# A change to a kernel

A Trainium2 kernel in raw Bass. Each change is traced through the code before it is run; then its result is given, and at the end why.

## The inputs

From the reference program:

~~~python
D_MODEL = 1024
BATCH = 1
SEQ = 256
DEPTH = 2
ATTN_HEADS = 8
HEAD_DIM = 64
ATTN_WIDTH = ATTN_HEADS * HEAD_DIM
POOL_WINDOWS = (2, 4, 8, 16)
POOL_GROUPS = len(POOL_WINDOWS)
POOL_GROUP_DIM = 64
POOL_WIDTH = POOL_GROUPS * POOL_GROUP_DIM
HGRN_HEADS = 4
HGRN_HEAD_DIM = 64
HGRN_WIDTH = HGRN_HEADS * HGRN_HEAD_DIM
MIX_WIDTH = ATTN_WIDTH + POOL_WIDTH + HGRN_WIDTH
SPLIT_SIZES = (ATTN_WIDTH, ATTN_WIDTH, ATTN_WIDTH, POOL_WIDTH, HGRN_WIDTH, HGRN_WIDTH, HGRN_WIDTH, HGRN_WIDTH)
IN_WIDTH = sum(SPLIT_SIZES)
D_FF = 2816
MOBA_BLOCK = 256
MOBA_TOPK = 3
MOBA_Q_CHUNK = 64
HGRN_CHUNK = 64
ROPE_THETA = 10000.0
EPS = 1e-6
NEG_INF = -1e30
LB_FLOOR = 1e-20
kernel_name = 'hybrid_moba_pool_hgrn2_macaron'
_drawn_inputs = setup_inputs
def setup_inputs(seed: int = 0) -> dict:
    key = jax.random.key(seed)
    ks = jax.random.split(key, 18)
    f32 = jnp.float32
    def normal(k, shape, scale):
        return jax.random.normal(k, shape, f32) * scale
    def gain(k, shape):
        return 1.0 + 0.05 * jax.random.normal(k, shape, f32)
    return {
        'x': normal(ks[0], (BATCH, SEQ, D_MODEL), 1.0),
        'ffn1_norm': gain(ks[1], (DEPTH, D_MODEL)),
        'ffn1_w_gate': normal(ks[2], (DEPTH, D_MODEL, D_FF), D_MODEL ** -0.5),
        'ffn1_w_up': normal(ks[3], (DEPTH, D_MODEL, D_FF), D_MODEL ** -0.5),
        'ffn1_w_down': normal(ks[4], (DEPTH, D_FF, D_MODEL), D_FF ** -0.5),
        'mix_norm': gain(ks[5], (DEPTH, D_MODEL)),
        'w_in': normal(ks[6], (DEPTH, D_MODEL, IN_WIDTH), D_MODEL ** -0.5),
        'q_norm': gain(ks[7], (DEPTH, HEAD_DIM)),
        'k_norm': gain(ks[8], (DEPTH, HEAD_DIM)),
        'pool_w': normal(ks[9], (DEPTH, POOL_GROUPS, POOL_GROUP_DIM, POOL_GROUP_DIM), POOL_GROUP_DIM ** -0.5),
        'pool_scale': gain(ks[10], (DEPTH, POOL_WIDTH)),
        'hgrn_lb': normal(ks[11], (DEPTH, HGRN_WIDTH), 0.5),
        'hgrn_out_norm': gain(ks[12], (DEPTH, HGRN_HEAD_DIM)),
        'w_out': normal(ks[13], (DEPTH, MIX_WIDTH, D_MODEL), MIX_WIDTH ** -0.5),
        'ffn2_norm': gain(ks[14], (DEPTH, D_MODEL)),
        'ffn2_w_gate': normal(ks[15], (DEPTH, D_MODEL, D_FF), D_MODEL ** -0.5),
        'ffn2_w_up': normal(ks[16], (DEPTH, D_MODEL, D_FF), D_MODEL ** -0.5),
        'ffn2_w_down': normal(ks[17], (DEPTH, D_FF, D_MODEL), D_FF ** -0.5),
    }
def setup_inputs(seed=0):
    import zlib
    import numpy as np
    out = dict(_drawn_inputs(seed))
    spreads = {}
    factors = {'q_norm': 7.207, 'k_norm': 7.035, 'hgrn_lb': 2.684, 'hgrn_out_norm': 3.417}
    for name, (base, spread) in spreads.items():
        noise = np.random.default_rng([zlib.crc32(name.encode()), seed]).standard_normal(out[name].shape)
        drawn = base * np.exp(spread * noise) if base else spread * noise
        out[name] = jnp.asarray(drawn.astype(out[name].dtype))
    for name, factor in factors.items():
        out[name] = (out[name] * factor).astype(out[name].dtype)
    return out
~~~

## The kernel

This version passes the check below. Parts that the changes do not touch are left out, as marked.

~~~python
from contextlib import ExitStack
import numpy as np
import concourse.bass as bass
from concourse import mybir
from concourse.alu_op_type import AluOpType as ALU
F32 = mybir.dt.float32
F32R = mybir.dt.float32r
BF16 = mybir.dt.bfloat16
I32 = mybir.dt.int32
U16 = mybir.dt.uint16
ACT = mybir.ActivationFunctionType
AX = mybir.AxisListType.X
P = 128
SEQ, D, DEPTH, FF = 256, 1024, 2, 2816
TILES = SEQ // P
KT = D // P
FT = FF // P
HEADS, HD = 8, 64
ATTN = HEADS * HD
POOL_WINDOWS = (2, 4, 8, 16)
POOL, HGRN, HH = 256, 256, 4
IN_WIDTH = 3 * ATTN + POOL + 4 * HGRN
EPS = 1e-6
NEG = -1e30
# ... lines 25 to 41 left out
QF, IG, QA, KA, VA, UP = range(6)
IN_COLS = [(3 * ATTN + POOL, 512), (3 * ATTN + POOL + 512, 512), (0, 512), (512, 512), (1024, 512), (3 * ATTN, POOL)]
LEVELS = [0, 32, 16, 8, 4, 2, 1, 64, 128]
PACKED = 7
LN_SHIFT = 40
BAND0 = P + 16
GU = 0
TR = 2
DN = 4
class Signal:
    def __init__(self, sem, per_layer, start=0):
        self.sem, self.per, self.start = sem, per_layer, start
    def at(self, l, n):
        return l * self.per + (self.start + n)
# ... lines 56 to 62 left out
def bc(ap, axis, shape):
    return ap.unsqueeze(axis).to_broadcast(shape)
def build(nc, a, out):
    ctx = ExitStack()
    with ctx:
        base = (nc.sbuf_base + 31) // 32 * 32
        cursor = [base]
        def place(name, shape, dt=F32, at=None):
            size = int(np.prod(shape[1:])) * {F32: 4, F32R: 4, BF16: 2, I32: 4}[dt]
            if at is None:
                at = cursor[0]
                cursor[0] += (size + 31) // 32 * 32
            return nc.alloc_sbuf_tensor_at(name, shape, dt, offset=at), at
        raw, _ = place("raw", [P, RAW, UNIT])
        whi, _ = place("whi", [P, 2, BLOCK], F32R)
        wlo, _ = place("wlo", [P, 2, BLOCK], F32R)
        x, _ = place("x", [P, TILES, D])
        xn, xn_at = place("xn", [P, TILES, D])
        hT_hi, _ = place("hT_hi", [P, KT, SEQ], F32R)
# ... lines 82 to 93 stand in the diff
        lbf, _ = place("lbf", [P, DEPTH, 2])
        oml, _ = place("oml", [P, DEPTH, 2])
        lbin, _ = place("lbin", [P, 2, DEPTH, 2])
        lbe, _ = place("lbe", [P, 8])
        halfneg, _ = place("halfneg", [P, 8])
        ss, _ = place("ss", [P, TILES, 2])
        var, _ = place("var", [P, TILES])
        rstd, _ = place("rstd", [P, TILES])
        hss, _ = place("hss", [P, 5, 8])
        hvar, _ = place("hvar", [P, 5, 8])
        hrs, _ = place("hrs", [P, 5, 8])
        scl, _ = place("scl", [P, TILES, 8])
        mx, _ = place("mx", [P, TILES, 8])
        nb, _ = place("nb", [P, TILES, 8])
        rows, _ = place("rows", [P, TILES, 8])
        rinv, _ = place("rinv", [P, TILES, 8])
        arena = cursor[0]
        act_hi, _ = place("act_hi", [P, FT, SEQ], F32R)
        act_lo, _ = place("act_lo", [P, FT, SEQ], F32R)
        ffn_end = cursor[0]
        cursor[0] = arena
        fsig, fsig_at = place("fsig", [P, 2 * SEQ])
        small, _ = place("small", [P, 2 * SEQ])
        key, _ = place("key", [P, 2 * SEQ])
        qry, _ = place("qry", [P, 2 * SEQ])
        pc, _ = place("pc", [P, 2 * SEQ])
        dec, _ = place("dec", [P, 2, 2 * SEQ])
        kl, _ = place("kl", [P, 2, 2 * SEQ])
        ql, _ = place("ql", [P, 2, 2 * SEQ])
        sp, _ = place("sp", [P, 8, 64])
        st, _ = place("st", [P, 8, P])
        s128, _ = place("s128", [P, 4, P])
        ig, _ = place("ig", [P, TILES, 512])
        qk, qk_at = place("qk", [P, 2, TILES, 512])
        rtmp, rtmp_at = place("rtmp", [P, 512])
        vv, _ = place("vv", [P, TILES, 512])
        qkT, _ = place("qkT", [P, 2, 4, SEQ])
        pT, _ = place("pT", [P, 2, 512])
        cursor[0] = max(cursor[0], ffn_end)
        assert cursor[0] <= nc.sbuf_usable_end, cursor[0] - nc.sbuf_usable_end
        qf, _ = place("qf", [P, TILES, 512], at=qk_at)
        p0, _ = place("p0", [P, 8, P], at=fsig_at)
        p1, _ = place("p1", [P, 8, SEQ], at=qk_at)
        dT, _ = place("dT", [P, 2, SEQ], at=rtmp_at)
        gs, _ = place("gs", [P, 2 * SEQ], at=xn_at)
        osq, _ = place("osq", [P, 2 * SEQ], at=xn_at + 2048)
        ya, _ = place("ya", [P, TILES, 512], at=xn_at + 4096)
        un, _ = place("un", [P, TILES, POOL], at=xn_at + 4096)
        ps = ctx.enter_context(nc.psum_tensor("ps", [P, 8, 512], F32))
        def signal(name, per, start=0):
            return Signal(ctx.enter_context(nc.semaphore(name)), per, start)
        consts_in = signal("consts_in", 0)
        lb_in = signal("lb_in", 0)
        x_in = [signal(f"x_in{t}", 0) for t in range(TILES)]
        ident_in = signal("ident_in", 0)
        gain_in = signal("gain_in", 3 * 16)
        raw_in = [signal(f"raw_in{i}", UNITS // RAW * 32) for i in range(RAW)]
        out_done = signal("out_done", 0)
        passed = signal("passed", 0)
        poolw_zero = signal("poolw_zero", 0)
        lb_exp = signal("lb_exp", 0)
        setup_v = signal("setup_v", 0)
        ready_v = signal("ready_v", 0)
        hi_ready = signal("hi_ready", UNITS)
        lo_ready = signal("lo_ready", UNITS, RAW)
        unit_used = signal("unit_used", UNITS, 4)
# ... lines 160 to 175 left out
        proj_out = signal("proj_out", 12)
# ... lines 177 to 182 left out
        pc_ready = signal("pc_ready", 1)
# ... lines 184 to 195 left out
        rope_ready = signal("rope_ready", 4)
        qkT_done = signal("qkT_done", 4)
        qkT_out_a = signal("qkT_out_a", 2)
# ... lines 199 to 205 stand in the diff
        yp_hi = signal("yp_hi", 1)
        yp_lo = signal("yp_lo", 1)
        ho_done = signal("ho_done", 1)
        yh_ready = signal("yh_ready", 1)
        yhT_done = signal("yhT_done", 1)
        yh_hi = signal("yh_hi", 1)
        yh_lo = signal("yh_lo", 1)
        pT_done = signal("pT_done", 3)
        pT_a = signal("pT_a", 3)
        pT_v = signal("pT_v", 3)
        pv_done = signal("pv_done", 3)
# ... lines 217 to 224 left out
        def tok(t):
            return slice(t * P, (t + 1) * P)
        def half(n):
            return slice(n * 512, (n + 1) * 512)
# ... lines 229 to 232 left out
        def load_unit(sp_, l, block, h, src, cols, pair=0):
            u = 2 * block + h
            s = u % RAW
            sp_.wait_ge(lo_ready.sem, l * UNITS + pair * 4 + (u + 1))
            plain_wait(sp_)
            for dst, view in src(raw[:, s, 0:cols]):
                sp_.dma_start(dst, view).then_inc(raw_in[s].sem, 16)
        def split_hi(act, l, block, h, cols=UNIT, pair=0):
# ... lines 241 to 245 left out
            act.activation(whi[:, slot(block), at:at + cols], raw[:, s, 0:cols], ACT.Copy).then_inc(hi_ready.sem, 1)
        def split_lo(dve, l, block, h, cols=UNIT, pair=0):
# ... lines 248 to 251 left out
            dve.tensor_tensor(wlo[:, w, at:at + cols], raw[:, u % RAW, 0:cols],
                              whi[:, w, at:at + cols].bitcast(F32), ALU.subtract).then_inc(lo_ready.sem, 1)
# ... lines 254 to 297 left out
        def norm_rows(dve, chain, l, n, t):
            dve.wait_ge(sq_ready.sem, sq_ready.at(l, 2 * n + t + 1))
            chain.step(dve.tensor_scalar(var[:, t:t + 1], ss[:, t, 0:1], ss[:, t, 1:2], 1.0 / D, ALU.add, ALU.mult))
            dve.tensor_scalar(var[:, t:t + 1], var[:, t:t + 1], EPS, None, ALU.add).then_inc(var_ready.sem, 1)
# ... lines 302 to 304 left out
            dve.scalar_tensor_tensor(xn[:, t, :], x[:, t, :], rstd[:, t:t + 1], gain[:, :], ALU.mult,
                                     ALU.mult).then_inc(xn_ready.sem, 1)
# ... lines 307 to 318 left out
        def bank_view(bank, lo=0, n=512, inner=P):
            return ps[:, bank, lo:lo + n].rearrange("p (j t) -> p j t", t=inner)
        def norm_hi(act, l, n, t, bank):
            for g in range(2):
                act.wait_ge(xT_done.sem, xT_done.at(l, 4 * n + 2 * t + g + 1))
                act.activation(hT_hi[:, 4 * g:4 * g + 4, tok(t)], bank_view(bank + g), ACT.Copy).then_inc(hhi_ready.sem, 1)
        def norm_lo(dve, l, n, t, bank):
            for g in range(2):
                dve.wait_ge(hhi_ready.sem, hhi_ready.at(l, 4 * n + 2 * t + g + 1))
                dve.tensor_tensor(hT_lo[:, 4 * g:4 * g + 4, tok(t)], bank_view(bank + g),
                                  hT_hi[:, 4 * g:4 * g + 4, tok(t)].bitcast(F32), ALU.subtract).then_inc(hlo_ready.sem, 1)
        def add_residual(dve, l, stage_no, t, banks, factor):
# ... lines 331 to 335 left out
            for hf in range(2):
                dve.scalar_tensor_tensor(x[:, t, half(hf)], ps[:, banks[t][hf], :], factor, x[:, t, half(hf)], ALU.mult,
                                         ALU.add).then_inc(resid.sem, 1)
# ... lines 339 to 371 left out
        def chunk_hi(act, l, f, c, t, pair=0):
# ... lines 373 to 375 left out
            act.activation(act_hi[:, bass.ds(first, 2), tok(t)], bank_view(TR + t, 0, CHUNK),
                           ACT.Copy).then_inc(ahi_ready.sem, 1)
        def chunk_product(dve, l, f, c, t, pair=0):
            n = idx(f, c, t)
            dve.wait_ge(gate_ready.sem, l * 4 * CHUNKS + pair * 4 + (n + 1))
            dve.tensor_tensor(xn[:, t, 0:CHUNK], xn[:, t, CHUNK:2 * CHUNK], ps[:, GU + t, CHUNK:2 * CHUNK],
                              ALU.mult).then_inc(prod_ready.sem, 1)
        def chunk_lo(dve, l, f, c, t, pair=0):
# ... lines 384 to 386 left out
            dve.tensor_tensor(act_lo[:, bass.ds(first, 2), tok(t)], bank_view(TR + t, 0, CHUNK),
                              act_hi[:, bass.ds(first, 2), tok(t)].bitcast(F32), ALU.subtract).then_inc(alo_ready.sem, 1)
# ... lines 389 to 470 left out
        def proj_products(pe, l, part, t, between=None):
            block = B_IN + part
            width = IN_COLS[part][1]
            if part >= 3:
                pe.wait_ge(proj_out.sem, proj_out.at(l, 2 * (part - 3) + t + 1))
# ... lines 476 to 492 left out
        def proj_wait(eng, l, part, t):
            if t == 0:
                eng.wait_ge(proj_done.sem, proj_done.at(l, part + 1))
            else:
                eng.wait_ge(unit_used.sem, unit_used.at(l, 2 * (B_IN + part) + 2))
        def head_rows(h):
            return slice(64 * (h % 2), 64 * (h % 2) + 64)
        def level_products(pe, l, v):
# ... lines 501 to 504 left out
            if v == PACKED + 1:
                pe.wait_ge(proj_out.sem, proj_out.at(l, 2 * KA + 2))
            plain_wait(pe)
            for h in range(HH):
                r, hh, bank = head_rows(h), h // 2, (TR if v <= PACKED else 0) + h % 2
                ks = (key if b == 0 else kl[:, v % 2, :])[r, hh * SEQ:(hh + 1) * SEQ]
                qs = (qry if b == 0 else ql[:, v % 2, :])[r, hh * SEQ:(hh + 1) * SEQ]
                if b <= 32:
                    for c in range(4):
                        at = (2 * hh + c // 2) * 64
                        mm = pe.matmul(ps[64 * (c % 2):64 * (c % 2) + 64, bank, at:at + 64], ks[:, c * 64:c * 64 + 64],
                                       qs[:, c * 64:c * 64 + 64], start=True, stop=True)
                elif b == 64:
                    for t in range(TILES):
                        at = (2 * hh + t) * 64
                        mm = pe.matmul(ps[0:64, bank, at:at + 64], ks[:, t * P:t * P + 64], qs[:, t * P + 64:(t + 1) * P],
                                       start=True, stop=True)
                else:
                    mm = pe.matmul(ps[:, bank, hh * P:(hh + 1) * P], ks[:, 0:P], qs[:, P:SEQ], start=True, stop=True)
            mm.then_inc(lev_done.sem, 1)
        def s_bank(t, h):
# ... lines 526 to 528 left out
            return (6 if hh < 2 else 2) + par, (hh % 2) * SEQ
        def mix_tensor(pe, l):
            pe.wait_ge(consts_in.sem, 16 * N_CONSTS)
# ... lines 532 to 534 left out
            def qf_transpose():
                pe.wait_ge(proj_out.sem, proj_out.at(l, 2))
                for which in (1, 0):
                    for ft in range(2):
                        for t in range(TILES):
                            mm = pe.transpose(ps[:, TR + which, ft * SEQ + t * P:ft * SEQ + (t + 1) * P],
# ... lines 541 to 544 left out
            for part in (QA, KA, VA, UP):
                for t in range(TILES):
                    proj_products(pe, l, part, t)
                    level_products(pe, l, 2 * (part - QA) + t)
            level_products(pe, l, 8)
            for w in range(2):
                for t in range(TILES):
                    bank = (2, 3, 0, 1)[2 * w + t]
                    pe.wait_ge(rope_ready.sem, rope_ready.at(l, 2 * w + t + 1))
                    if t == 0:
                        pe.wait_ge(lev_out_a.sem, lev_out_a.at(l, w + 1))
# ... lines 556 to 571 stand in the diff
            pe.wait_ge(st_ready.sem, st_ready.at(l, 2))
            for t in range(TILES):
                for h in range(HH):
                    o = ps[:, 1, t * 256 + h * 64:t * 256 + (h + 1) * 64]
                    mm = pe.matmul(o, st[:, 4 * (h % 2) + 2 * (h // 2) + t, :], ig[:, t, h * 64:(h + 1) * 64], start=True,
                                   stop=t == 0)
                    if t == 1:
# ... lines 579 to 613 stand in the diff
            probs_transpose(pe, l, 2)
            y_transpose(pe, l, 0)
            probs_values(pe, l, 2)
            pe.wait_ge(ya_lo.sem, ya_lo.at(l, 1))
            out_products(pe, l, 1, 0, (0,))
            y_transpose(pe, l, 1)
            out_products(pe, l, 1, 0, (1,)).then_inc(dn_done.sem, 1)
            pe.wait_ge(ya_lo.sem, ya_lo.at(l, 2))
            out_products(pe, l, 1, 1, between=lambda: norm_transpose(pe, l, 2, 0, 4))
# ... lines 623 to 626 left out
        def probs_transpose(pe, l, n):
            if n > 0:
                pe.wait_ge(pT_a.sem, pT_a.at(l, n))
                pe.wait_ge(pT_v.sem, pT_v.at(l, n))
            for j in range(8):
                h, kt = batch(n, j)
                src = p0[:, h, :] if n == 0 else p1[:, h, kt * P:(kt + 1) * P]
                mm = pe.transpose(ps[:, 4 + j // 4, (j % 4) * P:(j % 4 + 1) * P], src, ident[:, :])
            mm.then_inc(pT_done.sem, 1)
        def probs_values(pe, l, n):
            pe.wait_ge(pT_a.sem, pT_a.at(l, n + 1))
            pe.wait_ge(pT_v.sem, pT_v.at(l, n + 1))
            for h in (range(8) if n == 0 else range(4 * (n - 1), 4 * n)):
                tiles = 1 if n == 0 else 2
                for kt in range(tiles):
                    j = h if n == 0 else h - 4 * (n - 1) + 4 * kt
                    mm = pe.matmul(ps[:, min(n, 1), h * HD:(h + 1) * HD], pT[:, j // 4, (j % 4) * P:(j % 4 + 1) * P],
                                   vv[:, kt, h * HD:(h + 1) * HD], start=kt == 0, stop=kt == tiles - 1)
            mm.then_inc(pv_done.sem, 1)
# ... lines 646 to 650 left out
        def out_products(pe, l, j, t, halves=(0, 1), between=None):
            block = B_OUT + j
            for h in halves:
                if t == 0:
                    unit_ready(pe, l, block, h)
                for k in range(2):
                    if between and (h, k) == (1, 1):
                        between()
                    at = 2 * h + k
                    kt = at + (4 if j == 0 else 0)
                    mm = products(pe, [ps[:, DN_MIX[t][n], :] for n in range(2)], hT_hi[:, kt, tok(t)],
                                  hT_lo[:, kt, tok(t)], slot(block), [at * D, at * D + 512], j == 0 and at == 0,
                                  j == 1 and at == 3)
                if t == 1:
                    mm.then_inc(unit_used.sem, 1)
            return mm
# ... lines 667 to 669 left out
        def proj_copy(act, l, part, t, dst):
            proj_wait(act, l, part, t)
            act.activation(dst, ps[:, PROJ[part][t], 0:IN_COLS[part][1]], ACT.Copy).then_inc(proj_out.sem, 1)
# ... lines 673 to 677 left out
        def mix_scalar(act, l):
# ... lines 679 to 684 left out
            act.activation(fsig[:, :], ps[:, TR + 1, :], ACT.Sigmoid).then_inc(sig_ready.sem, 1)
# ... lines 686 to 688 left out
            act.wait_ge(proj_out.sem, proj_out.at(l, 4))
# ... lines 690 to 692 left out
            act.activation(fsig[:, :], fsig[:, :], ACT.Ln).then_inc(ln_ready.sem, 1)
# ... lines 694 to 696 left out
            for part in (QA, KA, VA, UP):
                for t in range(TILES):
                    v = 2 * (part - QA) + t
                    if part in (QA, KA):
                        proj_wait(act, l, part, t)
# ... lines 702 to 704 left out
                        act.activation(osq[:, :], ps[:, PROJ[part][t], :], ACT.Square).then_inc(hsq_ready.sem, 1)
                        proj_copy(act, l, part, t, qk[:, part - QA, t, :])
                    elif part == VA:
                        proj_copy(act, l, part, t, vv[:, t, :])
                    else:
                        proj_copy(act, l, part, t, un[:, t, :])
                    if v + 2 <= PACKED + 1:
                        level_decay(act, l, v + 2)
                    if part < UP:
                        split_hi(act, l, B_IN + part + 2, t, unit_cols(B_IN + part + 2))
            act.wait_ge(clear_done.sem, clear_done.at(l, 1))
            act.wait_ge(lev_done.sem, lev_done.at(l, 8))
            act.activation(st[0:64, :, 64:P].rearrange("p (b n) t -> p b n t", b=2),
                           ps[0:64, TR:TR + 2, 0:256].rearrange("p b (n t) -> p b n t", t=64),
                           ACT.Copy).then_inc(lev_out_a.sem, 1)
            act.wait_ge(lev_done.sem, lev_done.at(l, 9))
            act.activation(s128[:, :, :].rearrange("p (b n) t -> p b (n t)", b=2), ps[:, 0:2, 0:256],
                           ACT.Copy).then_inc(lev_out_a.sem, 1)
            for w in range(2):
                act.wait_ge(qkT_done.sem, qkT_done.at(l, 2 * w + 1))
                act.activation(qkT[:, w, :, tok(0)], bank_view((2, 0)[w]), ACT.Copy).then_inc(qkT_out_a.sem, 1)
            def softmax_exp(t, heads):
                for h in heads:
                    bank, at = s_bank(t, h)
                    keys = (t + 1) * P
# ... lines 730 to 756 stand in the diff
            probs_out(1)
            probs_out(2)
            for t in range(TILES):
                act.wait_ge(yaT_done.sem, yaT_done.at(l, t + 1))
                act.activation(hT_hi[:, 0:4, tok(t)], bank_view(t), ACT.Copy).then_inc(ya_hi.sem, 1)
        def mix_vector(dve, chain, l):
            dve.wait_ge(consts_in.sem, 16 * N_CONSTS)
# ... lines 764 to 766 left out
            for ft in range(2):
                cols = slice(ft * SEQ, (ft + 1) * SEQ)
                ins = dve.tensor_scalar(fsig[:, cols], fsig[:, cols], oml_now[:, ft:ft + 1], lbf_now[:, ft:ft + 1],
                                        ALU.mult, ALU.add)
            chain.step(ins)
            chain.step(dve.tensor_scalar(small[:, :], fsig[:, :], 2.0 ** -32, None, ALU.is_lt))
            chain.step(dve.tensor_scalar(dec[:, 0, :], small[:, :], 2.0 ** LN_SHIFT - 1.0, 1.0, ALU.mult, ALU.add))
            dve.tensor_tensor(fsig[:, :], fsig[:, :], dec[:, 0, :], ALU.mult).then_inc(f_ready.sem, 1)
            dve.wait_ge(sig_ready.sem, sig_ready.at(l, 2))
            for ft in range(2):
                cols = slice(ft * SEQ, (ft + 1) * SEQ)
                dve.tensor_scalar(key[:, cols], key[:, cols], oml_now[:, ft:ft + 1], None, ALU.mult)
            dve.scalar_tensor_tensor(qry[:, :], ps[:, TR, :], HD ** -0.5, qry[:, :], ALU.mult,
                                     ALU.mult).then_inc(kq_ready.sem, 1)
# ... lines 781 to 787 stand in the diff
                dve.wait_ge(lev_done.sem, lev_done.at(l, v + 1))
                plain_wait(dve)
                for par in range(2):
                    ins = dve.copy_predicated(sp[:, 4 * par:4 * par + 4, :], bc(levmask[:, v, :], 1, [P, 4, 64]),
                                              bank_view(TR + par, 0, 256, 64))
                ins.then_inc(lev_out.sem, 1)
            def level_factors(v):
                b = LEVELS[v]
                dve.wait_ge(dec_ready.sem, dec_ready.at(l, v))
                if v >= 3:
                    dve.wait_ge(lev_done.sem, lev_done.at(l, v - 1))
                fl, fr = level_halves(dec[:, v % 2, :], b)
                dve.scalar_tensor_tensor(level_halves(kl[:, v % 2, :], b)[0], fl, 1.0, level_halves(key[:, :], b)[0],
                                         ALU.min, ALU.mult)
                dve.scalar_tensor_tensor(level_halves(ql[:, v % 2, :], b)[1], fr, 1.0, level_halves(qry[:, :], b)[1],
                                         ALU.min, ALU.mult).then_inc(kq_ready.sem, 1)
            def head_squares(n):
                nh = 8
                dve.wait_ge(hsq_ready.sem, hsq_ready.at(l, n + 1))
                dve.tensor_reduce(hss[:, n, 0:nh], osq[:, :].rearrange("p (h d) -> p h d", d=HD), AX,
                                  ALU.add).then_inc(hsum_done.sem, 1)
# ... lines 809 to 822 stand in the diff
                dve.wait_ge(qkT_done.sem, qkT_done.at(l, 2 * w + 2))
                dve.tensor_copy(qkT[:, w, :, tok(1)], bank_view((3, 1)[w])).then_inc(qkT_out_v.sem, 1)
            for t in range(TILES):
                dve.wait_ge(hrs_ready.sem, hrs_ready.at(l, t + 1))
                dve.tensor_scalar(scl[:, t, :], hrs[:, t, :], HD ** -0.5, None, ALU.mult)
            def softmax_bias(n):
                t, heads = (0, slice(0, 8)) if n == 0 else (1, slice(4 * n - 4, 4 * n))
                dve.wait_ge(s_done.sem, s_done.at(l, n + 1))
                keys = (t + 1) * P
                for par in range(2):
                    first = heads.start + par
                    dve_in = bank_view(s_bank(t, first)[0], 0, 512, keys)
                    ins = dve.tensor_reduce(mx[:, t, first:heads.stop:2], dve_in, AX, ALU.max)
                chain.step(ins)
                dve.scalar_tensor_tensor(nb[:, t, heads], mx[:, t, heads], -1.0, scl[:, t, heads], ALU.mult,
# ... lines 838 to 868 stand in the diff
                                  bc(rinv[:, t, :], 2, [P, 8, HD]), ALU.mult).then_inc(ya_ready.sem, 1)
            def attention_lo(t):
                dve.wait_ge(ya_hi.sem, ya_hi.at(l, t + 1))
                dve.tensor_tensor(hT_lo[:, 0:4, tok(t)], bank_view(t), hT_hi[:, 0:4, tok(t)].bitcast(F32),
                                  ALU.subtract).then_inc(ya_lo.sem, 1)
            attention_rows(0)
            split_block(split_lo, dve, l, B_OUT + 1)
            probs_out(1)
            probs_out(2)
# ... lines 878 to 880 left out
        def mix_pool(pool, chain, l):
# ... lines 882 to 890 left out
            chain.step(pool.tensor_tensor(g3, g3, ig[:, :, 256:512], ALU.mult))
            gh = gs[:, :].rearrange("p (h d) -> p h d", d=HD)
            pool.tensor_tensor(gh, gh, rgain[:, bass.ds(l, 1), 4, :].to_broadcast([P, 8, HD]), ALU.mult).then_inc(gate_done.sem, 1)
            pool.wait_ge(pc_ready.sem, pc_ready.at(l, 1))
            def level_difference(v):
# ... lines 896 to 898 left out
                src = pc[:, :].rearrange("p (n j) -> p n j", j=2 * b)
                dst = dec[:, v % 2, :].rearrange("p (n j) -> p n j", j=2 * b)
                if b < P:
                    ref = src[:, :, b - 1:b].to_broadcast([P, 2 * SEQ // (2 * b), 2 * b])
                    pool.tensor_tensor(dst, src, ref, ALU.subtract).then_inc(dif_ready.sem, 1)
                else:
                    ref = src[:, :, b - 1:b].to_broadcast([P, 2, b])
                    pool.tensor_tensor(dst[:, :, 0:b], src[:, :, 0:b], ref, ALU.subtract)
                    pool.tensor_copy(dst[:, :, b:2 * b], src[:, :, b:2 * b]).then_inc(dif_ready.sem, 1)
# ... lines 908 to 910 left out
            def rotate(w, t):
                part = QA + w
                head_rstd(2 * w + t)
                pool.wait_ge(proj_out.sem, proj_out.at(l, 2 * part + t + 1))
# ... lines 915 to 924 left out
                pool.tensor_tensor(z, z, tmp, ALU.add).then_inc(rope_ready.sem, 1)
# ... lines 926 to 938 left out
            pool.wait_ge(lev_out.sem, lev_out.at(l, PACKED))
            pool.wait_ge(dif_ready.sem, dif_ready.at(l, 8))
            for c in range(2):
# ... lines 942 to 944 left out
                r = slice(64 * c, 64 * c + 64)
# ... lines 946 to 948 left out
        oml_now, _ = place("oml_now", [P, 2], at=None)
        lbf_now, _ = place("lbf_now", [P, 2])
        pscale_now, _ = place("pscale_now", [P, 2])
        rope_now, _ = place("rope_now", [P, TILES, 4, HD])
        pool_now, _ = place("pool_now", [P, 2, P])
        assert cursor[0] <= nc.sbuf_usable_end, cursor[0] - nc.sbuf_usable_end
        layer_ready = signal("layer_ready", 4)
        poolw_in = signal("poolw_in", 4 * 16)
        def layer_tables(pool, l):
            pool.wait_ge(consts_in.sem, 16 * N_CONSTS)
# ... lines 959 to 961 left out
            for dst, src in ((oml_now, oml), (lbf_now, lbf), (pscale_now, lbin[:, 1])):
                pool.tensor_copy(dst[:, :], src[:, bass.ds(l, 1), :].rearrange("p o c -> p (o c)")).then_inc(
                    layer_ready.sem, 1)
            for k in range(4):
                for t in range(TILES):
                    ins = pool.tensor_tensor(rope_now[:, t, k, :], trig[:, t, k % 2, :],
                                             rgain[:, bass.ds(l, 1), k, :].rearrange("p o d -> p (o d)"), ALU.mult)
            ins.then_inc(layer_ready.sem, 1)
            pool.wait_ge(layer_ready.sem, layer_ready.at(l, 4))
            for g in range(4):
                r = slice(64 * (g % 2), 64 * (g % 2) + 64)
                pool.dma_start(pool_now[r, g // 2, r],
                               a["pool_w"][bass.ds(l, 1), g].rearrange("o c e -> (o c) e")).then_inc(poolw_in.sem, 16)
# ... lines 975 to 980 stand in the diff
                    sp_.dma_start(ident[:, :], a["c_ident"]).then_inc(ident_in.sem, 16)
            def load_gain(l, n, name):
                if n > 0:
                    sp_.wait_ge(xn_ready.sem, xn_ready.at(l, 2 * n))
                plain_wait(sp_)
                src = a[name][bass.ds(l, 1), :]
                sp_.dma_start(gain[:, :], src.to_broadcast([P, D])).then_inc(gain_in.sem, 16)
            def gate_up(l, f, c, h, pair=0):
                wg, wu = (("ffn1_w_gate", "ffn1_w_up"), ("ffn2_w_gate", "ffn2_w_up"))[f]
                def src(dst):
                    d = dst.rearrange("p (k g c) -> p k g c", k=4, g=2)
# ... lines 992 to 995 left out
            def rows_of(l, name, first, per, width, col=0):
                def src(dst):
                    d = dst.rearrange("p (k c) -> p k c", k=per)
# ... lines 999 to 1006 left out
            def load_ffn(l, f):
                b0, bd = (B_FFN1, B_FFN2)[f], (B_DOWN1, B_DOWN2)[f]
                for h in range(2):
                    load_unit(sp_, l, b0, h, gate_up(l, f, 0, h), UNIT)
                with chunk_pairs(sp_) as i:
                    for e in range(2):
                        for h in range(2):
                            load_unit(sp_, l, b0 + 1 + e, h, gate_up(l, f, 1 + e, h, i), UNIT, i)
# ... lines 1015 to 1017 left out
                for j in range(DOWN):
                    cols = unit_cols(bd + j)
                    per = cols // D
                    for h in range(2):
                        load_unit(sp_, l, bd + j, h, rows_of(l, name, (4 * j + h * per) * P, per, D), cols)
            with sp_.Fori(0, DEPTH) as l:
                sp_.wait_ge(xn_ready.sem, xn_ready.at(l, 0))
                load_gain(l, 0, "ffn1_norm")
                load_ffn(l, 0)
                for part, (col, width) in enumerate(IN_COLS):
                    for h in range(2):
                        load_unit(sp_, l, B_IN + part, h, rows_of(l, "w_in", h * 512, 4, width, col), 4 * width)
                load_gain(l, 2, "ffn2_norm")
                for j in range(2):
                    for h in range(2):
                        load_unit(sp_, l, B_OUT + j, h, rows_of(l, "w_out", (512 if j == 0 else 0) + h * 256, 2, D), UNIT)
                load_ffn(l, 1)
            for t in range(TILES):
                sp_.wait_ge(resid.sem, 12 + (DEPTH - 1) * 12 + 8 + 2 * t + 2)
                sp_.dma_start(out[0, tok(t), :], x[:, t, :]).then_inc(out_done.sem, 16)
            sp_.wait_ge(out_done.sem, 32)
        @block.gpsimd
        def _(pool):
            pool.memset(halfneg[:, :], -0.5)
# ... lines 1042 to 1054 stand in the diff
            with pool.Fori(0, DEPTH) as l:
                chain = Chain(pchain, pool, l)
                for n in range(3):
                    for t in range(TILES):
# ... lines 1059 to 1080 left out
        @block.vector
        def _(dve):
            dve.sem_inc(lo_ready.sem, RAW)
            dve.sem_inc(prod_ready.sem, 2)
            dve.sem_inc(alo_ready.sem, 2)
            dve.sem_inc(xn_ready.sem, 6)
            dve.wait_ge(lb_in.sem, 16)
            vsteps = [0]
            def link(ins):
                vsteps[0] += 1
                ins.then_inc(setup_v.sem, 1)
                dve.wait_ge(setup_v.sem, vsteps[0])
            link(dve.tensor_tensor(lbe[:, 4:6], lbin[:, 0, 0, :], lbin[:, 0, 1, :], ALU.max))
            dve.tensor_tensor(lbe[:, 0:2], lbin[:, 0, 0, :], lbe[:, 4:6], ALU.subtract)
            link(dve.tensor_tensor(lbe[:, 2:4], lbin[:, 0, 1, :], lbe[:, 4:6], ALU.subtract))
            dve.sem_inc(lb_exp.sem, 1)
            dve.wait_ge(lb_exp.sem, 2)
            link(dve.tensor_tensor(lbe[:, 4:6], lbe[:, 0:2], lbe[:, 2:4], ALU.add))
            link(dve.reciprocal(lbe[:, 6:8], lbe[:, 4:6]))
            link(dve.tensor_tensor(lbt[:, 1, :], lbe[:, 0:2], lbe[:, 6:8], ALU.mult))
            link(dve.tensor_scalar(lbf[:, :, :], lbt[:, :, :], LB_FLOOR, None, ALU.max))
            link(dve.tensor_scalar(oml[:, :, :], lbt[:, :, :], -1.0, 1.0, ALU.mult, ALU.add))
# ... lines 1103 to 1121 left out
        def _(pe):
            pe.sem_inc(unit_used.sem, 4)
            pe.wait_ge(ident_in.sem, 16)
            with pe.Fori(0, DEPTH) as l:
                norm_transpose(pe, l, 0, 0, TR)
                ffn_tensor(pe, l, 0)
                mix_tensor(pe, l)
# ... lines 1129 to 1136 stand in the diff
    tok = np.arange(SEQ)
    inv = THETA ** (-np.arange(HD // 2, dtype=np.float32) / np.float32(HD // 2))
    ang = (tok.astype(np.float32)[:, None] * inv[None, :].astype(np.float32)).astype(np.float32)
    cos, sin = np.cos(ang), np.sin(ang)
    trig = np.stack([np.concatenate([cos, cos], 1), np.concatenate([-sin, sin], 1)], 1)
    trig = trig.reshape(TILES, P, 2, HD).transpose(1, 0, 2, 3).astype(np.float32)
    s, t = np.arange(64)[:, None], np.arange(64)[None, :]
    levels = []
    for b in LEVELS[:PACKED]:
# ... lines 1146 to 1150 left out
    levels = np.tile(np.stack(levels, 1).astype(np.int32), (2, 1, 1))
    band = np.zeros((len(POOL_WINDOWS), SEQ, SEQ), np.float64)
    for g, w in enumerate(POOL_WINDOWS):
        for q in range(SEQ):
            lo = max(0, q + 1 - w)
            band[g, lo:q + 1, q] = 1.0 / min(q + 1, w)
            band[g, q, q] -= 1.0
    keep = (np.arange(2 * SEQ) % P != 0)
# ... lines 1159 to 1171 stand in the diff
    swapped = [np.concatenate([g[:, HD // 2:], g[:, :HD // 2]], 1) for g in (q, k)]
    gains = np.stack([q, swapped[0], k, swapped[1], o], 1)[None]
    rows = np.stack([arrays.pop(name) for name in ("hgrn_lb", "pool_scale")])
    rows = rows.reshape(2, DEPTH, 2, P).transpose(3, 0, 1, 2)
    return {"head_gains": np.ascontiguousarray(gains), "feature_rows": np.ascontiguousarray(rows)}
def kernel(**inputs):
# ... lines 1178 to 1180 left out
    arrays = {name: np.ascontiguousarray(v) for name, v in inputs.items()}
    arrays.update(constants())
    arrays.update(small_operands(arrays))
    args = {name: nc.dram_tensor(name, v.shape, mybir.dt.from_np(v.dtype), kind="ExternalInput").ap()
            for name, v in arrays.items()}
    out = nc.dram_tensor("out", (1, SEQ, D), F32, kind="ExternalOutput").ap()
    build(nc, args, out)
    return run_bass_kernel_spmd(nc, [arrays], core_ids=[0]).results[0]["out"]
~~~

## The check

Each version is built for the chip and then run in the instruction-level simulator with its race detector on. The run must end, and the outputs must be finite and agree with the reference within bounds. A version can fail by a data race, a semaphore race, a deadlock, NaN or inf, wrong values, a read of memory that it has not written, or a refusal by the build. The simulator fills memory that was never written with NaN and refuses most reads of bytes that still belong to an earlier tile.

## Change 1, to the kernel above

~~~diff
--- before.py
+++ after.py
@@ -82,12 +82,11 @@
         hT_lo, _ = place("hT_lo", [P, KT, SEQ], F32R)
         gain, _ = place("gain", [P, D])
         ident, _ = place("ident", [P, P])
-        ident16, _ = place("ident16", [P, P], BF16)
-        causal16, _ = place("causal16", [P, P], BF16)
+        bits, _ = place("bits", [P, 2 * P + 2 * SEQ], BF16)
+        ident16, causal16, scan_keep = bits[:, 0:P], bits[:, P:2 * P], bits[:, 2 * P:]
         levmask, _ = place("levmask", [P, PACKED, 64], I32)
-        scan_keep, _ = place("scan_keep", [P, 2 * SEQ], BF16)
-        band0, _ = place("band0", [P, 4, BAND0])
-        band1, _ = place("band1", [P, 4, P])
+        bands, _ = place("bands", [P, 4, BAND0 + P])
+        band0, band1 = bands[:, :, 0:BAND0], bands[:, :, BAND0:]
         trig, _ = place("trig", [P, TILES, 2, HD])
         rgain, _ = place("rgain", [P, DEPTH, 5, HD])
         lbt, _ = place("lbt", [P, DEPTH, 2])
@@ -199,7 +198,7 @@
         qkT_out_v = signal("qkT_out_v", 2)
         s_done = signal("s_done", 3)
         nb_ready = signal("nb_ready", 3)
-        exp_done = signal("exp_done", 3)
+        exp_done = signal("exp_done", 4)
         dT_done = signal("dT_done", 1)
         dT_out = signal("dT_out", 1)
         yp_done = signal("yp_done", 1)
@@ -556,16 +555,24 @@
                     for j in range(4):
                         mm = pe.transpose(ps[:, bank, j * P:(j + 1) * P], qk[:, w, t, j * P:(j + 1) * P], ident[:, :])
                     mm.then_inc(qkT_done.sem, 1)
+            pe.wait_ge(proj_out.sem, proj_out.at(l, 12))
+            for g in range(4):
+                rows_ = slice(64 * (g % 2), 64 * (g % 2) + 64)
+                at = (g // 2) * SEQ
+                pe.matmul(ps[rows_, 6, at:at + BAND0], un[:, 0, g * 64:(g + 1) * 64], band0[:, g, :], start=g < 2,
+                          stop=False, skip_group_check=True)
+                mm = pe.matmul(ps[rows_, 6, at + P:at + SEQ], un[:, 1, g * 64:(g + 1) * 64], band1[:, g, :], start=False,
+                               stop=True, skip_group_check=True)
+            mm.then_inc(dT_done.sem, 1)
             pe.wait_ge(qkT_out_a.sem, qkT_out_a.at(l, 2))
             pe.wait_ge(qkT_out_v.sem, qkT_out_v.at(l, 2))
-            pe.wait_ge(proj_out.sem, proj_out.at(l, 12))
             def scores(t, heads):
                 keys = (t + 1) * P
                 for h in heads:
                     bank, at = s_bank(t, h)
                     pe.matmul(ps[:, bank, at:at + keys], qkT[head_rows(h), 0, h // 2, tok(t)],
                               qkT[head_rows(h), 1, h // 2, 0:keys], start=True, stop=True)
-                    mm = pe.matmul(ps[:, bank, at + t * P:at + keys], ident16[:, :], causal16[:, :], start=False, stop=True,
+                    mm = pe.matmul(ps[:, bank, at + t * P:at + keys], ident16, causal16, start=False, stop=True,
                                    skip_group_check=True)
                 mm.then_inc(s_done.sem, 1)
             scores(0, range(HEADS))
@@ -579,35 +586,28 @@
                         mm = pe.matmul(o, s128[:, 2 * (h % 2) + h // 2, :], ig[:, 0, h * 64:(h + 1) * 64], start=False,
                                        stop=True)
             mm.then_inc(ho_done.sem, 1)
-            for g in range(4):
-                rows_ = slice(64 * (g % 2), 64 * (g % 2) + 64)
-                at = (g // 2) * SEQ
-                pe.matmul(ps[rows_, 0, at:at + BAND0], un[:, 0, g * 64:(g + 1) * 64], band0[:, g, :], start=g < 2,
-                          stop=False, skip_group_check=True)
-                mm = pe.matmul(ps[rows_, 0, at + P:at + SEQ], un[:, 1, g * 64:(g + 1) * 64], band1[:, g, :], start=False,
-                               stop=True, skip_group_check=True)
-            mm.then_inc(dT_done.sem, 1)
+            pe.wait_ge(dT_out.sem, dT_out.at(l, 1))
             scores(1, range(0, 4))
+            scores(1, range(4, HEADS))
+            pe.wait_ge(poolw_in.sem, poolw_in.at(l, 4 * 16))
+            for g2 in range(2):
+                mm = pe.matmul(ps[:, 0, g2 * SEQ:(g2 + 1) * SEQ], pool_now[:, g2, :], dT[:, g2, :], start=True, stop=True)
+            mm.then_inc(yp_done.sem, 1)
+            pe.wait_ge(exp_done.sem, exp_done.at(l, 2))
+            probs_transpose(pe, l, 0)
             pe.wait_ge(yh_ready.sem, yh_ready.at(l, 1))
             for ft in range(2):
                 for t in range(TILES):
                     mm = pe.transpose(ps[:, 1, ft * SEQ + t * P:ft * SEQ + (t + 1) * P],
                                       osq[:, t * 256 + ft * P:t * 256 + (ft + 1) * P], ident[:, :])
             mm.then_inc(yhT_done.sem, 1)
-            pe.wait_ge(dT_out.sem, dT_out.at(l, 1))
-            pe.wait_ge(poolw_in.sem, poolw_in.at(l, 4 * 16))
-            for g2 in range(2):
-                mm = pe.matmul(ps[:, 0, g2 * SEQ:(g2 + 1) * SEQ], pool_now[:, g2, :], dT[:, g2, :], start=True, stop=True)
-            mm.then_inc(yp_done.sem, 1)
-            scores(1, range(4, HEADS))
-            pe.wait_ge(exp_done.sem, exp_done.at(l, 1))
-            probs_transpose(pe, l, 0)
             pe.wait_ge(yp_lo.sem, yp_lo.at(l, 1))
-            pe.wait_ge(yh_lo.sem, yh_lo.at(l, 1))
-            pe.wait_ge(exp_done.sem, exp_done.at(l, 2))
-            out_products(pe, l, 0, 0)
             probs_values(pe, l, 0)
             pe.wait_ge(exp_done.sem, exp_done.at(l, 3))
+            out_products(pe, l, 0, 0, (0,))
+            pe.wait_ge(yh_lo.sem, yh_lo.at(l, 1))
+            out_products(pe, l, 0, 0, (1,))
+            pe.wait_ge(exp_done.sem, exp_done.at(l, 4))
             probs_transpose(pe, l, 1)
             out_products(pe, l, 0, 1)
             probs_values(pe, l, 1)
@@ -730,27 +730,28 @@
                     ins = act.activation((p0, p1)[t][:, h, :], ps[:, bank, at:at + keys], ACT.Exp, bias=nb[:, t, h:h + 1],
                                          scale=scl[:, t, h:h + 1], accum_out=rows[:, t, h:h + 1])
                 ins.then_inc(exp_done.sem, 1)
+            act.wait_ge(dT_done.sem, dT_done.at(l, 1))
+            act.activation(dT[:, :, :].rearrange("p g t -> p (g t)"), ps[:, 6, :], ACT.Copy).then_inc(dT_out.sem, 1)
             act.wait_ge(nb_ready.sem, nb_ready.at(l, 1))
-            softmax_exp(0, range(8))
+            softmax_exp(0, range(0, 4))
             act.wait_ge(ho_done.sem, ho_done.at(l, 1))
             act.activation(osq[:, :], ps[:, 1, :], ACT.Square).then_inc(hsq_ready.sem, 1)
-            act.wait_ge(dT_done.sem, dT_done.at(l, 1))
-            act.activation(dT[:, :, :].rearrange("p g t -> p (g t)"), ps[:, 0, :], ACT.Copy).then_inc(dT_out.sem, 1)
-            act.wait_ge(yhT_done.sem, yhT_done.at(l, 1))
-            act.activation(hT_hi[:, 6:8, :].rearrange("p g t -> p (g t)"), ps[:, 1, :], ACT.Copy).then_inc(yh_hi.sem, 1)
+            softmax_exp(0, range(4, 8))
             act.wait_ge(nb_ready.sem, nb_ready.at(l, 2))
             softmax_exp(1, range(0, 4))
+            def probs_out(n):
+                act.wait_ge(pT_done.sem, pT_done.at(l, n + 1))
+                if n > 0:
+                    act.wait_ge(pv_done.sem, pv_done.at(l, n))
+                act.activation(pT[:, 0, :], ps[:, 4, :], ACT.Copy).then_inc(pT_a.sem, 1)
             act.wait_ge(yp_done.sem, yp_done.at(l, 1))
             for g in range(2):
                 ins = act.activation(hT_hi[:, 4 + g, :], ps[:, 0, g * SEQ:(g + 1) * SEQ], ACT.Copy,
                                      scale=pscale_now[:, g:g + 1])
             ins.then_inc(yp_hi.sem, 1)
-            def probs_out(n):
-                act.wait_ge(pT_done.sem, pT_done.at(l, n + 1))
-                if n > 0:
-                    act.wait_ge(pv_done.sem, pv_done.at(l, n))
-                act.activation(pT[:, 0, :], ps[:, 4, :], ACT.Copy).then_inc(pT_a.sem, 1)
             probs_out(0)
+            act.wait_ge(yhT_done.sem, yhT_done.at(l, 1))
+            act.activation(hT_hi[:, 6:8, :].rearrange("p g t -> p (g t)"), ps[:, 1, :], ACT.Copy).then_inc(yh_hi.sem, 1)
             act.wait_ge(nb_ready.sem, nb_ready.at(l, 3))
             softmax_exp(1, range(4, 8))
             split_block(split_hi, act, l, B_OUT + 1)
@@ -781,7 +782,7 @@
             dve.wait_ge(ln_ready.sem, ln_ready.at(l, 1))
             chain.step(dve.scalar_tensor_tensor(fsig[:, :], small[:, :], -LN_SHIFT * float(np.log(2.0)), fsig[:, :],
                                                 ALU.mult, ALU.add))
-            dve.tensor_tensor_scan(pc[:, :], scan_keep[:, :], fsig[:, :], 0.0, ALU.mult, ALU.add).then_inc(pc_ready.sem, 1)
+            dve.tensor_tensor_scan(pc[:, :], scan_keep, fsig[:, :], 0.0, ALU.mult, ALU.add).then_inc(pc_ready.sem, 1)
             split_block(split_lo, dve, l, B_IN + 3)
             dve.wait_ge(clear_done.sem, clear_done.at(l, 1))
             def level_take(v):
@@ -809,14 +810,15 @@
                 dve.wait_ge(hsum_done.sem, hsum_done.at(l, n + 1))
                 dve.tensor_scalar(hvar[:, n, 0:nh], hss[:, n, 0:nh], 1.0 / HD, EPS, ALU.mult,
                                   ALU.add).then_inc(hvar_ready.sem, 1)
+            level_factors(1)
             for part in (QA, KA, VA, UP):
                 for t in range(TILES):
                     v = 2 * (part - QA) + t
-                    if v > 0:
-                        level_take(v - 1)
-                    level_factors(v + 1)
                     if part in (QA, KA):
-                        head_squares(2 * (part - QA) + t)
+                        head_squares(v)
+                    if v < PACKED:
+                        level_take(v)
+                        level_factors(v + 2)
                     if part < UP:
                         split_lo(dve, l, B_IN + part + 2, t, unit_cols(B_IN + part + 2))
             for w in range(2):
@@ -838,31 +840,31 @@
                                          ALU.mult).then_inc(nb_ready.sem, 1)
             softmax_bias(0)
             head_squares(4)
+            softmax_bias(1)
             dve.wait_ge(hrs_ready.sem, hrs_ready.at(l, 5))
             dve.wait_ge(gate_done.sem, gate_done.at(l, 1))
             hv = "p (h d) -> p h d"
             chain.step(dve.tensor_tensor(osq[:, :].rearrange(hv, d=HD), ps[:, 1, :].rearrange(hv, d=HD),
                                          bc(hrs[:, 4, :], 2, [P, 8, HD]), ALU.mult))
             dve.tensor_tensor(osq[:, :], osq[:, :], gs[:, :], ALU.mult).then_inc(yh_ready.sem, 1)
-            softmax_bias(1)
-            dve.wait_ge(yh_hi.sem, yh_hi.at(l, 1))
-            dve.tensor_tensor(hT_lo[:, 6:8, :].rearrange("p g t -> p (g t)"), ps[:, 1, :],
-                              hT_hi[:, 6:8, :].rearrange("p g t -> p (g t)").bitcast(F32),
-                              ALU.subtract).then_inc(yh_lo.sem, 1)
+            def probs_out(n):
+                dve.wait_ge(pT_done.sem, pT_done.at(l, n + 1))
+                if n > 0:
+                    dve.wait_ge(pv_done.sem, pv_done.at(l, n))
+                dve.tensor_copy(pT[:, 1, :], ps[:, 5, :]).then_inc(pT_v.sem, 1)
             dve.wait_ge(yp_hi.sem, yp_hi.at(l, 1))
             for g in range(2):
                 ins = dve.scalar_tensor_tensor(hT_lo[:, 4 + g, :], ps[:, 0, g * SEQ:(g + 1) * SEQ], pscale_now[:, g:g + 1],
                                                hT_hi[:, 4 + g, :].bitcast(F32), ALU.mult, ALU.subtract)
             ins.then_inc(yp_lo.sem, 1)
+            probs_out(0)
+            dve.wait_ge(yh_hi.sem, yh_hi.at(l, 1))
+            dve.tensor_tensor(hT_lo[:, 6:8, :].rearrange("p g t -> p (g t)"), ps[:, 1, :],
+                              hT_hi[:, 6:8, :].rearrange("p g t -> p (g t)").bitcast(F32),
+                              ALU.subtract).then_inc(yh_lo.sem, 1)
             softmax_bias(2)
-            def probs_out(n):
-                dve.wait_ge(pT_done.sem, pT_done.at(l, n + 1))
-                if n > 0:
-                    dve.wait_ge(pv_done.sem, pv_done.at(l, n))
-                dve.tensor_copy(pT[:, 1, :], ps[:, 5, :]).then_inc(pT_v.sem, 1)
-            probs_out(0)
             def attention_rows(t):
-                dve.wait_ge(exp_done.sem, exp_done.at(l, 1 + 2 * t))
+                dve.wait_ge(exp_done.sem, exp_done.at(l, 2 + 2 * t))
                 chain.step(dve.reciprocal(rinv[:, t, :], rows[:, t, :]))
                 dve.wait_ge(pv_done.sem, pv_done.at(l, 1 + 2 * t))
                 dve.tensor_tensor(ya[:, t, :].rearrange(hv, d=HD), ps[:, t, :].rearrange(hv, d=HD),
@@ -975,6 +977,7 @@
         block = ctx.enter_context(nc.Block())
         @block.sync
         def _(sp_):
+            sp_.dma_start(lbin[:, :, :, :], a["feature_rows"]).then_inc(lb_in.sem, 16)
             for t in range(TILES):
                 sp_.dma_start(x[:, t, :], a["x"][0, tok(t), :]).then_inc(x_in[t].sem, 16)
                 if t == 0:
@@ -1042,13 +1045,11 @@
             pool.memset(pool_now[:, :, :], 0.0)
             pool.memset(lbt[:, :, :], 0.0).then_inc(poolw_zero.sem, 1)
             pool.wait_ge(poolw_zero.sem, 1)
-            pool.dma_start(lbin[:, :, :, :], a["feature_rows"]).then_inc(lb_in.sem, 16)
             pool.dma_start(rgain[:, :, :, :], a["head_gains"].to_broadcast([P, DEPTH, 5, HD])).then_inc(consts_in.sem, 16)
-            for dst, name in ((trig, "c_trig"), (levmask, "c_levels"), (ident16, "c_ident16"), (causal16, "c_causal"),
-                              (scan_keep, "c_keep"), (band0, "c_band0"), (band1, "c_band1")):
-                idx_ = tuple(slice(None) for _ in a[name].shape)
-                dst = dst[idx_].bitcast(U16) if name in BITS16 else dst[idx_]
-                pool.dma_start(dst, a[name]).then_inc(consts_in.sem, 16)
+            pool.dma_start(trig[:, :, :, :], a["c_trig"]).then_inc(consts_in.sem, 16)
+            pool.dma_start(levmask[:, :, :], a["c_levels"]).then_inc(consts_in.sem, 16)
+            pool.dma_start(bits[:, :].bitcast(U16), a["c_bits"]).then_inc(consts_in.sem, 16)
+            pool.dma_start(bands[:, :, :], a["c_bands"]).then_inc(consts_in.sem, 16)
             for t in range(TILES):
                 pool.wait_ge(x_in[t].sem, 16)
                 pool.sem_inc(resid.sem, 8 + 2 if t == 0 else 2)
@@ -1129,8 +1130,7 @@
                 ffn_tensor(pe, l, 1)
 V_STEPS = 16
 P_STEPS = 11
-BITS16 = ("c_ident16", "c_causal", "c_keep")
-N_CONSTS = 8
+N_CONSTS = 5
 def constants():
     def bits16(table):
         return (np.ascontiguousarray(table, dtype=np.float32).view(np.uint32) >> 16).astype(np.uint16)
@@ -1159,13 +1159,10 @@
     q, k = np.arange(P)[:, None], np.arange(P)[None, :]
     return {
         "c_ident": np.eye(P, dtype=np.float32),
-        "c_ident16": bits16(np.eye(P)),
-        "c_causal": bits16(np.where(k <= q, 0.0, NEG)),
+        "c_bits": bits16(np.concatenate([np.eye(P), np.where(k <= q, 0.0, NEG), np.broadcast_to(keep, (P, 2 * SEQ))], 1)),
         "c_trig": trig,
         "c_levels": levels,
-        "c_keep": bits16(np.broadcast_to(keep, (P, 2 * SEQ))),
-        "c_band0": np.ascontiguousarray(band[:, :P, :BAND0].transpose(1, 0, 2)).astype(np.float32),
-        "c_band1": np.ascontiguousarray(band[:, P:, P:].transpose(1, 0, 2)).astype(np.float32),
+        "c_bands": np.concatenate([band[:, :P, :BAND0], band[:, P:, P:]], 2).transpose(1, 0, 2).astype(np.float32, order="C"),
     }
 def small_operands(arrays):
     q, k, o = (arrays.pop(name) for name in ("q_norm", "k_norm", "hgrn_out_norm"))
~~~

### Trace

1. The hunks in order.
 - Tables: `ident16`, `causal16` and `scan_keep` become slices of `bits`; `band0` and `band1` become slices of `bands`.
 - `exp_done` goes from 3 to 4 per layer.
 - TensorE: the pool matmuls move from bank 0 to bank 6, before `scores(0)`. The later scores, yp, probs transpose, yh transpose and out products are reordered, and `out_products(pe, l, 0, 0)` is split by half.
 - ScalarE: the `dT` copy is earlier and from bank 6, the t=0 exponentials are split in two, and `yh_hi` comes after `probs_out(0)`.
 - VectorE: `scan_keep` loses its index, the level loop is reordered, `softmax_bias(1)` is earlier, yh_lo comes after `probs_out(0)`, and `attention_rows` waits 2+2t.
 - DMA: `lbin` moves to the sync queue and there are five constant loads.
 - Host: `N_CONSTS = 5`, `c_bits`, `c_bands`.

2. Packed tables. `bits` is 768 bf16 = 1536 B; the old three are 256+256+1024 = 1536 B. `bands` is 4·272·4 = 4352 B; the old two are 2304+2048 = 4352 B. All are multiples of 32, so growth is 0. On the host, eye (128), causal (128) and keep (512) concatenate to [128, 768], in the order of the slices; bool keep promotes to float before `bits16`. `c_bands` joins [4,128,144] and [4,128,128] on axis 2, giving [128,4,272] after the transpose; `order="C"` makes it contiguous. Slices at 0:144 and 144: match. Each operand keeps its partition dimension, a unit step inside and element alignment. It closes.

3. Do the constant waits reach the right total? The increments are rgain, trig, levels, bits and bands: 5·16 = 80. TensorE, VectorE and GpSimd wait on `16 * N_CONSTS` = 80, the full total. `BITS16` has no printed use left.

4. `lbin` on sync. One DMA gives 16 on `lb_in`; VectorE waits `lb_in.sem, 16` before its first read. The old DMA also counted only on `lb_in`, never on `consts_in`. Whatever ordered the GpSimd read of `lbin[:, 1]` rests on `lb_in` or on VectorE's setup, neither of which depends on the issuing queue; lines 959 to 961 are left out. The preceding GpSimd memsets name other tensors.

5. Is bank 6 free when the pool matmuls write it? `pe.wait_ge(proj_out.sem, proj_out.at(l, 12))` now stands before them. All twelve projection copies run on ScalarE, and the `Square` reads of the same banks precede their copies in its FIFO queue. The level products use 2, 3 and 0, 1. The transposes just before write 2, 3, 0, 1. Bank 6 has no other reader open.
 Flags: g=0 and g=1 have `start=True` on rows 0-63 and 64-127, clearing the whole bank for those quadrants. g=2 and g=3 write columns 256 on with bits clear, so they overwrite. The band1 matmul at `at + P` adds on the 16 columns band0 covered and overwrites the remaining 112. This agrees with the PSUM page of the Trainium skill on zero regions.

6. `dT` shares bytes with `rtmp`, and is now written earlier. Could GpSimd's rotate still be using it? TensorE waits `rope_ready.at(l, 2 * w + t + 1)`, reaching 4 before the last transposes. That increment sits on `tensor_tensor(z, z, tmp, ALU.add)`, the final operation of each rotate. Then `dT_done` orders ScalarE. The chain is rope_ready 4, TensorE, dT_done 1, copy. It closes for the printed users.
 `un` starts at xn+4096, as does `ya`; `ya` is written after `pv_done` 1, behind the pool matmuls in TensorE order.

7. Next writers of banks 6 and 7: `scores(1, range(0, 4))`. `s_bank` gives 6+par for heads 0-3 and 2+par for 4-7. The wait `dT_out.at(l, 1)` precedes them. `scores(0)` uses an unprinted branch, but it is issued between: could it hit bank 6? In the old order heads 0-3 of tile 1 wrote banks 6 and 7 before any wait on the t=0 exponentials, so a passing t=0 layout cannot live there. The transposes into 4 and 5 wait exactly for those exponentials, which fits 4 and 5. Heads 4-7 write banks 2 and 3, whose q transposes were evacuated under `qkT_out_a` 2 and `qkT_out_v` 2.

8. Banks 0 and 1. yp writes bank 0 after the k transpose there was copied (`qkT_out_a` 2) and after `dT_out`. `probs_values(0)` overwrites bank 0 after `yp_lo`, which follows ScalarE's `yp_hi`. Bank 1: ho is read by `Square`, then by the multiply that leads to `yh_ready`; the yh transposes wait for it. `probs_values(1)` writes bank 1 after `yh_lo`, which follows `yh_hi`. Every pair is ordered.

9. `exp_done` values per layer: 1 = tile 0 heads 0-3, 2 = tile 0 heads 4-7, 3 = tile 1 heads 0-3, 4 = the last. `probs_transpose(0)` waits 2, so all of `p0` is written and banks 4 and 5 are read. `out_products(.., (0,))` waits 3, which frees 6 and 7, where the old code waited for the same event as 2. `probs_transpose(1)` waits 4, as old 3. `attention_rows(0)` waits 2 and `attention_rows(1)` waits 4. Layer 1 adds 4 through `per`, and four calls make four increments.

10. Split out products. Half 0 reads kt 4 and 5 after `yp_lo`; half 1 reads 6 and 7 after `yh_lo`. `at == 0` starts once, in half 0; half 1 accumulates in the same banks with nothing started there between. `unit_ready` is called for each h.

11. Cycle search in the tail. ScalarE: dT, exp 1, Square, exp 2, nb 2, exp 3, yp_hi, probs_out(0), yh_hi, nb 3, exp 4. VectorE: nb 1, squares(4), nb 2, yh_ready, yp_lo, probs_out(0), yh_lo, nb 3, attention_rows(0). TensorE: dT_done, s 1, ho, s 2, s 3, yp, pT 1, yhT, pv 1, out products.
 `softmax_bias(1)` needs s 2, which needs `dT_out`, issued before any nb wait. `dT_done` needs only copies and ropes already behind. `yp_hi` needs yp, issued before the exp_done 2 wait. pT 1 needs exp 2; `yhT` needs `yh_ready`, which does not wait on yp. nb 3 needs s 3, already issued, and yh_lo. exp 4 follows; TensorE reaches that wait after everything it depends on. `attention_rows(0)` needs pv 1, which needs both `probs_out(0)` copies, already ahead in both queues. No cycle.

12. VectorE level loop. Old sequence: f1, s0, split0, t0, f2, s1, split1, t1, f3. New: f1, s0, t0, f2, split0, s1, t1, f3, split1. Only the splits move after take and factors. Does this stall TensorE? At v=0, take(0) needs level product 0; f2 needs `dec_ready` 2, made by ScalarE at v=0 before its split_hi. split0 fills block B_IN+4, read first at v=4. At v=3, take(3) needs `lev_done` 4 with KA, whose weights were split before the loop. At v=6, take(6) and f8; at v=7 nothing. Takes cover 0..6 and factors 1..8, as before. The buffer wait `lev_done.at(l, v - 1)` still guards `kl` and `ql`: f8 waits 7, past level 6. The GpSimd interleaving is left out, but its inputs from squares, takes and factors come in the old relative order.

13. `osq`: head_squares(4) reads it after `hsq_ready` 5. The multiply writing it follows `hrs_ready` 5, which depends on that sum, and TensorE transposes after `yh_ready`. Moving bias(1) between writes only `mx` and `nb`. Chain step counts stay the same: one per bias, one for yh, two rows.

14. No fault stands. The riskiest new access is the pool result in bank 6 with its early copy into `dT` over `rtmp`; `proj_out.at(l, 12)`, `rope_ready` 4 and `dT_out.at(l, 1)` close it. The residual risk is in left-out lines: `s_bank` for tile 0, GpSimd's order, and other users of the renamed tables. The forecast is that it passes.

Verdict before the run: it passes the check (chance of passing: 90 in 100).

### Result

The version failed with a data race.

~~~text
RaceCondition: Single-core race (core 0)
WRITE(lbt_63) without proper synchronization with prior op WRITE(lbt_63) which is Pool instruction #7, but this WRITE is only synchronized with Pool instructions through #4.
Prior Instruction I-752 :  PL Memset out=[dt.float32@lbt_63_set:[[4, 128], [1, 4]]] mode=Const constant=0  update:S[poolw_zero]++1
Current Instruction I-1844 : DVE TensorTensor wait:S[setup_v]>=4 out=[dt.float32@lbt_63_set+2:[[4, 128], [1, 2]]] in=[dt.float32@lbe_67_set:[[8, 128], [1, 2]], dt.float32@lbe_67_set+6:[[8, 128], [1, 2]]] op=AluOpType.mult  update:S[setup_v]++1
~~~

## Trying a fix

VectorE's write of `lbt[:, 1, :]` is not ordered after GpSimd's `pool.memset(lbt[:, :, :], 0.0)`. The message puts that memset at Pool instruction #7, while VectorE is synchronized only through #4; its `setup_v` wait of 4 counts VectorE's own steps. Before the change, the memset raised `poolw_zero`, GpSimd waited for 1, then issued the `lbin` DMA, so VectorE's `lb_in` wait of 16 implied the memset. Moving that DMA to the sync queue cut this chain. Step 4 checked `lbin` alone and missed `lbt`. VectorE needs the memset's completion before its setup, which also reads `lbt` whole for `lbf` and `oml`. Waiting directly on `poolw_zero` supplies it and keeps the DMA move; one wait covers every setup access.

~~~diff
--- before.py
+++ after.py
@@ -1087,4 +1087,5 @@
             dve.sem_inc(xn_ready.sem, 6)
             dve.wait_ge(lb_in.sem, 16)
+            dve.wait_ge(poolw_zero.sem, 1)
             vsteps = [0]
             def link(ins):
~~~

The memset's own increment of `poolw_zero` now precedes every VectorE access to `lbt`, and both GpSimd and VectorE may wait for the same count, since neither lowers it. The memset needs nothing from VectorE, so no cycle arises, and no count or space total changes. The remaining risk is a fault hidden behind this early race, mainly the left-out GpSimd order and tile 0's branch of `s_bank`; the traced bank 6 and `dT` chains make a pass likely. Chance of passing: 86 in 100.

The patched version passed the check.

The run confirms that the missing edge was the fault and the check finds no second one behind it; the patched version was not run on a chip. The patch cures it. VectorE's setup waits for the memset again, as before the change, while the DMA stays on the sync queue.

## Why change 1 failed

The rule is the check's: overlapping writes by two engines need a synchronising edge. The overview page of the Trainium skill agrees that engines are independent and synchronise only through semaphores.

On a chip a memset that landed after this write and before `lbf` and `oml` are computed from `lbt` would zero `lbt[:, 1, :]` and with it the lower bounds of layer 1, so the hazard is real. How often it would strike was not run; the DMA's fixed cost of roughly 2 µs may favour the memset, but it does not order it.

The trace in hindsight. Step 4 went wrong. It asked who reads `lbin`, found `lb_in` 16 intact, and passed over the memsets with "The preceding GpSimd memsets name other tensors." That they name other tensors is the point: the moved DMA had carried their completion to VectorE. Printed code showed it: the removed DMA line stood right after `pool.wait_ge(poolw_zero.sem, 1)`.

Step 6 lets `rope_ready` 4 cover every rotate. The total reaches 4 only after all four completion increments, so its conclusion holds. Step 14's "No fault stands" is false because of step 4; it sought the riskiest access in PSUM bank 6 and `dT`, where the patched version passed with the same code.

To carry over. When a DMA moves to another queue, list what its old queue had waited for before issuing it, and check whether a consumer of its semaphore also relied on that earlier work, here a memset of a different tensor.
